# A change to a kernel

A Trainium2 kernel in Tile. Each change is traced through the code before it is run; then its result is given, and at the end why.

## The inputs

From the reference program:

~~~python
D_MODEL = 1024
BATCH = 1
SEQ = 1024
DEPTH = 1
N_BRANCH = 4
MIX_WIDTH = D_MODEL // 4
S5_GROUP_CH = 16
S5_GROUPS = MIX_WIDTH // S5_GROUP_CH
S5_STATE = 64
SGU_CHUNK = 128
SGU_GROUPS = MIX_WIDTH // 64
DN_HEAD_DIM = 64
DN_HEADS = MIX_WIDTH // DN_HEAD_DIM
DN_CONV = 4
DN_CHUNK = 64
DIFF_V_DIM = 64
DIFF_HEADS = MIX_WIDTH // DIFF_V_DIM
DIFF_QK_DIM = DIFF_V_DIM // 2
ATTN_BLOCK = 128
D_FF = 2816
FFN_CONV = 3
EPS = 1e-6
IN_SIZES = (
    MIX_WIDTH,
    2 * MIX_WIDTH,
    3 * MIX_WIDTH,
    MIX_WIDTH,
    DN_HEADS,
    DN_HEADS,
    MIX_WIDTH,
    MIX_WIDTH,
    MIX_WIDTH,
    N_BRANCH * D_MODEL,
)
N_IN = sum(IN_SIZES)
IN_SPLITS = tuple(int(s) for s in np.cumsum(IN_SIZES)[:-1])
kernel_name = 'hybrid_parallel_gated_block'
_first_inputs = setup_inputs
_narrow_inputs = setup_inputs
~~~

The reference program's inputs, by name, type and shape:

~~~text
x: float32 [1, 1024, 1024]
norm_mix_g: float32 [1, 1024]
w_in: float32 [1, 1024, 6664]
s5_lam_re: float32 [1, 16, 64]
s5_lam_im: float32 [1, 16, 64]
s5_log_step: float32 [1, 16]
s5_b_re: float32 [1, 16, 64, 16]
s5_b_im: float32 [1, 16, 64, 16]
s5_c_re: float32 [1, 16, 16, 64]
s5_c_im: float32 [1, 16, 16, 64]
s5_d: float32 [1, 256]
s5_w_glu: float32 [1, 256, 256]
s5_b_glu: float32 [1, 256]
sgu_norm_g: float32 [1, 256]
sgu_w_s: float32 [1, 4, 128, 128]
sgu_b_s: float32 [1, 4, 128]
dn_conv_w: float32 [1, 4, 768]
dn_a_log: float32 [1, 4]
dn_dt_bias: float32 [1, 4]
dn_norm_g: float32 [1, 64]
diff_lq1: float32 [1, 32]
diff_lk1: float32 [1, 32]
diff_lq2: float32 [1, 32]
diff_lk2: float32 [1, 32]
diff_norm_g: float32 [1, 64]
w_br_s5: float32 [1, 256, 1024]
w_br_sgu: float32 [1, 256, 1024]
w_br_dn: float32 [1, 256, 1024]
w_br_diff: float32 [1, 256, 1024]
w_out: float32 [1, 1024, 1024]
norm_ffn_g: float32 [1, 1024]
ffn_w_up: float32 [1, 1024, 5632]
ffn_conv_w: float32 [1, 3, 5632]
ffn_conv_b: float32 [1, 5632]
ffn_w_down: float32 [1, 2816, 1024]
norm_final_g: float32 [1024]
~~~

## The kernel

This version passes the check below. Parts that the changes do not touch are left out, as marked.

~~~python
import itertools
import math
from contextlib import ExitStack
import numpy as np
import concourse.bass as bass
import concourse.tile as tile
from concourse import mybir
from concourse._compat import with_exitstack
F32 = mybir.dt.float32
F32R = mybir.dt.float32r
BF16 = mybir.dt.bfloat16
I32 = mybir.dt.int32
AF = mybir.ActivationFunctionType
ALU = mybir.AluOpType
AX = mybir.AxisListType
PSUM = bass.MemoryType.PSUM
DRAM = bass.MemoryType.DRAM
P = 128
L = 1024
NK = 8
EPS = 1e-6
NEG = -1.0e30
GELU_C = math.sqrt(2.0 / math.pi)
LAM_INIT = 0.8 - 0.6 * math.exp(-0.3 * 0)
N_FF = 22
S5_G = 16
S5_NG = 2
SLOPES = [2.0 ** (-8.0 * (h + 1) / 4) for h in range(4)]
B_S5, B_SGU, B_DN, B_Z, B_DQ, B_DK, B_DV, B_GATE = 0, 2, 6, 12, 14, 16, 18, 20
# ... lines 30 to 51 left out
def alibi_rows():
    t = np.arange(L)
    k = np.zeros((9, L), np.float32)
    k[0] = t % 128
    q = np.zeros((4, 9, L), np.float32)
    for j in range(8):
        k[1 + j] = t // 128 == j
        for h in range(4):
            q[h, 1 + j] = -SLOPES[h] * 128.0 * (t // 128 - j)
    for h in range(4):
        q[h, 0] = SLOPES[h]
    return k, q
class Builder:
    def __init__(self, ctx, tc, a, out):
        self.ctx, self.tc, self.nc, self.a, self.out = ctx, tc, tc.nc, a, out
        self.n = 0
        self.owed = 0.0
        self.lo_pool = False
        self.queue = iter(())
    def pool(self, stack, name, bufs=1, space=None, side=None):
        kw = {} if space is None else {"space": space}
        if side is not None:
            kw["side"] = side
        return stack.enter_context(self.tc.tile_pool(name=name, bufs=bufs, **kw))
    def mark(self, name):
        self.fill(FILL.get(name, 0.0))
    def fill(self, us):
        self.owed += us
        while self.owed > 0.0:
            with self.tc.high_priority(offset=-BEHIND):
                got = next(self.queue, None)
            if got is None:
                self.owed = 0.0
                break
            self.owed -= got
    def t(self, pool, shape, dt=F32, tag=None, bufs=None):
        self.n += 1
        kw = {} if bufs is None else {"bufs": bufs}
        return pool.tile(list(shape), dt, tag=tag, name=f"{tag}_{self.n}", **kw)
    def psums(self, stack, name, **bufs):
        self.pp = self.pool(stack, name, space=PSUM)
        self.pb = bufs
    def ps(self, tag="ps"):
        if tag not in self.pb:
            tag = "ps"
        return self.t(self.pp, [P, L if tag == "p2" else 512], F32, tag, self.pb[tag])
    def copy_to(self, eng, out, in_):
        if eng is self.nc.scalar:
            eng.copy(out, in_)
        else:
            eng.tensor_copy(out, in_)
    def split(self, hi, lo, src, e_hi=None, e_lo=None):
        self.copy_to(e_hi or self.nc.scalar, hi, src)
        (e_lo or self.nc.vector).tensor_tensor(lo, src, hi.bitcast(F32), op=ALU.subtract)
    def load_block(self, src, e_hi=None, e_lo=None, n=8, tag="w", step=8, bufs=(2, 2)):
        raw = self.t(self.wp, [P, 8, 128], F32, tag + "raw", bufs[0])
        self.nc.sync.dma_start(raw[:, :n, :], src)
        out = []
        for k0 in range(0, n, step):
            m = min(step, n - k0)
            hi = self.t(self.wp, [P, step, 128], F32R, tag + "hi", bufs[1])
            lo = self.t(self.wp, [P, step, 128], F32R, tag + "lo", bufs[1])
            self.split(hi[:, :m, :], lo[:, :m, :], raw[:, k0:k0 + m, :], e_hi, e_lo)
            out += [(hi[:, k, :], lo[:, k, :]) for k in range(m)]
        return out
    def mm3(self, out, pairs):
        n, last = 0, 3 * len(pairs) - 1
        for wh, wl, xh, xl in pairs:
            for w, x in ((wh, xh), (wl, xh), (wh, xl)):
                self.nc.tensor.matmul(out, w, x, start=n == 0, stop=n == last)
                n += 1
    def dense(self, w, x, evac, ps=None, width=L):
        for a in range(0, width, 512):
            s = slice(a, a + 512)
            o = ps() if ps else self.ps("pd")
            self.mm3(o, [(wh, wl, x[0][:, k, s], x[1][:, k, s]) for k, (wh, wl) in enumerate(w)])
            evac(s, o)
    def project(self, blk, evac, gate=False):
        e_lo = self.nc.gpsimd
        if gate:
            w = self.load_block(self.a["w_in"][blk], e_lo=e_lo, tag="g", step=4, bufs=(1, 2))
            ps = lambda: self.t(self.pg, [P, 512], F32, "pg", 2)
        else:
            w = self.load_block(self.a["w_in"][blk], e_lo=e_lo if self.lo_pool else None, step=4, bufs=(1, 3))
            ps = None
        self.dense(w, (self.h_hi, self.h_lo), evac, ps)
    def scaled(self, out, ps, s, sc=None):
        r = self.rt[:ps.shape[0], s]
        if sc is None:
            self.nc.vector.tensor_tensor(out, ps, r, op=ALU.mult)
        else:
            self.nc.vector.scalar_tensor_tensor(out, ps, sc, r, op0=ALU.mult, op1=ALU.mult)
    def rsqrt(self, pool, v, shape, tag):
        nc = self.nc
        y = self.t(pool, shape, F32, tag + "y")
        a = self.t(pool, shape, F32, tag + "a")
        nc.vector.tensor_scalar(a.bitcast(I32), v.bitcast(I32), 1, None, op0=ALU.logical_shift_right)
        nc.vector.tensor_scalar(y.bitcast(I32), a.bitcast(I32), -1.0, float(0x5F3759DF), op0=ALU.mult, op1=ALU.add)
        for _ in range(3):
            nc.vector.tensor_tensor(a, y, y, op=ALU.mult)
            nc.vector.scalar_tensor_tensor(a, a, -0.5, v, op0=ALU.mult, op1=ALU.mult)
            nc.vector.scalar_tensor_tensor(y, a, 1.5, y, op0=ALU.add, op1=ALU.mult)
        return y
# ... lines 155 to 169 left out
    def sincos_small(self, pool, th, shape, tag):
# ... lines 171 to 201 left out
        return t1, t2
    def norm_split(self, pool, x, g, hi, lo, ssq, first, e_add):
        nc = self.nc
        nc.scalar.activation(hi, x, AF.Copy, scale=g)
        nc.vector.scalar_tensor_tensor(lo, x, g, hi.bitcast(F32), op0=ALU.mult, op1=ALU.subtract)
        if first:
            nc.scalar.activation(ssq, x, AF.Square)
        else:
            sq = self.t(pool, ssq.shape, F32, "rms_sq", 2)
            nc.scalar.activation(sq, x, AF.Square)
            e_add.tensor_tensor(ssq, ssq, sq, op=ALU.add)
    def rms_scale(self, out, ssq, pool):
        n = out.shape[1]
        ps = self.ps()
        self.nc.tensor.matmul(ps[:, :n], self.mean_w, ssq, start=True, stop=True)
        self.rsqrt_act(out, ps[:, :n], 1.0, pool)
    def rsqrt_act(self, out, ps, sc, pool, tag="rms_t", bufs=1):
        nc = self.nc
        am = self.t(pool, [P, 2, out.shape[1]], F32, tag, bufs)
        a, m = am[:, 0], am[:, 1]
        nc.vector.tensor_scalar(m, ps, sc, EPS, op0=ALU.mult, op1=ALU.add)
        nc.scalar.activation(a, m, AF.Ln)
        nc.scalar.activation(out, a, AF.Exp, scale=-0.5)
        nc.vector.tensor_tensor(a, out, out, op=ALU.mult)
        nc.vector.scalar_tensor_tensor(a, a, -0.5, m, op0=ALU.mult, op1=ALU.mult)
        nc.vector.scalar_tensor_tensor(out, a, 1.5, out, op0=ALU.add, op1=ALU.mult)
    def setup(self):
        nc, tc, ctx = self.nc, self.tc, self.ctx
        self.cp = self.pool(ctx, "const", side="left")
        self.dp = self.pool(ctx, "dram", space=DRAM)
        self.c = self.t(self.cp, [P, C_END], F32, "consts")
        self.ident = self.c[:, C_ID:C_ID + 128]
        self.mean_w = self.t(self.cp, [P, 128], F32, "meanw")
        nc.vector.memset(self.mean_w, 1.0 / 1024)
        self.eps_col = self.t(self.cp, [P, 1], F32, "epscol")
        nc.vector.memset(self.eps_col, EPS)
        self.cols = self.t(self.cp, [P, self.a["cols"].shape[1]], F32, "cols")
        self.rt = self.t(self.cp, [P, L], F32, "rt")
    def col(self, name, n=None):
        o, w = COLS[name]
        return self.cols[:, o:o + w]
# ... lines 243 to 262 left out
    def dn_scalars(self, keep, pool):
# ... lines 264 to 289 left out
        S = [P, 8, 4]
# ... lines 291 to 322 left out
        G = self.t(cp, [P, 2, 8, 4], F32, "G")
# ... lines 324 to 330 left out
    def conv(self, c, t, s, halo, w, b=None):
# ... lines 332 to 344 left out
        if s.start == 0:
            nc.vector.tensor_copy(halo, t[:, 512 - n:512])
    def dn_conv(self, pool, blk, tag):
        nc = self.nc
        cw = self.col("dn_conv_w")[:, 4 * blk:4 * blk + 4]
        c = self.t(pool, [P, L], F32, tag)
        halo = self.t(pool, [P, 3], F32, "halo", 2)
        def evac(s, ps):
            t = self.t(pool, [P, 512], F32, "silt", 1)
            self.scaled(t, ps, s)
            self.conv(c, t, s, halo, cw)
            nc.scalar.activation(t, c[:, s], AF.Tanh, scale=0.5)
            nc.vector.scalar_tensor_tensor(c[:, s], t, 1.0, c[:, s], op0=ALU.add, op1=ALU.mult)
        self.project(B_DN + blk, evac)
        return c
    def dn_convs(self, pool, pr):
        return [self.dn_conv(pool, b, tag) for b, tag in ((pr, "sq"), (2 + pr, "sk"), (4 + pr, "sv"))]
    def to_tokens(self, src, f):
        pt = self.ps()
        for i in range(4):
            m = 4 * f + i
            self.nc.tensor.transpose(pt[:, 128 * i:128 * i + 128], src[:, 128 * m:128 * m + 128], self.ident)
        return pt
    def dn_pair(self, pool, pr, src):
        nc = self.nc
        v = nc.vector
        sq, sk, sv = src
        self.mark("tok")
        S = [P, 8, 2]
# ... lines 374 to 401 left out
        qh = self.t(pool, [P, 6, 8, 2], F32R, "qtyh")
# ... lines 403 to 406 left out
        sc = self.t(pool, [P, 3, 8, 2], F32, "sc3")
# ... lines 408 to 420 left out
        def row(i):
            src = (pt if i < 4 else pt2)[0:32, 128 * (i % 4):128 * (i % 4) + 128]
            r = self.t(pool, [32, 8, 128], F32R, "row", 2)
            v.tensor_tensor(r, src.unsqueeze(1).to_broadcast([32, 8, 128]), delta.unsqueeze(2).to_broadcast([32, 8, 128]), op=ALU.mult)
            return r.rearrange("p m t -> p (m t)")
        def spread(sel, r, f):
            ps = self.ps()
            nc.tensor.matmul(ps, self.sel[0:32, 128 * sel:128 * sel + 128], r[:, 512 * f:512 * f + 512], start=True, stop=True)
            return ps
# ... lines 430 to 448 left out
        E = self.t(pool, [P, 2, 8, 128], F32, "E")
        LT = self.t(pool, [P, 2, 8, 128], F32, "LT")
# ... lines 451 to 473 left out
        AT = E
# ... lines 475 to 479 left out
        X = self.t(pool, [64, 32, 32], F32, "row", 2)
# ... lines 481 to 506 left out
        for hh in range(2):
            for f in range(2):
# ... lines 509 to 517 left out
                for i, m in enumerate(ms):
                    nc.tensor.matmul(p2[:, 128 * i:128 * i + 128], LT16[:, 8 * hh + m, :], y[:, 128 * i:128 * i + 128], start=True, stop=True)
                nc.scalar.copy(w, p2)
                p3 = self.ps()
                for i, m in enumerate(ms):
                    nc.tensor.matmul(p3[:, 128 * i:128 * i + 128], Di[:, 8 * hh + m, :], w[:, 128 * i:128 * i + 128], start=True, stop=True)
                v.tensor_tensor(rk_tile[:, sl, :, hh, :], y.rearrange("p (m a d) -> p m a d", m=4, a=2),
                                p3.rearrange("p (m a d) -> p m a d", m=4, a=2), op=ALU.subtract)
        self.mark("wT")
        for f in range(2):
            pt = self.ps()
            sl = slice(4 * f, 4 * f + 4)
            for i in range(4):
                nc.tensor.transpose(pt[:, 128 * i:128 * i + 128], rk_tile[:, 4 * f + i, 1].rearrange("p h d -> p (h d)"), self.ident)
# ... lines 532 to 538 left out
        for ch in range(16):
            self.mark("chunk")
            m, hf = ch // 2, ch % 2
            rows, other = slice(64 * hf, 64 * hf + 64), slice(64 - 64 * hf, 128 - 64 * hf)
            u = rk_tile[rows, m, 0].rearrange("p h d -> p (h d)")
            p1 = self.ps()
            nc.tensor.matmul(p1[:, 0:128], wq[:, m, 128 * hf:128 * hf + 128], St, start=True, stop=True)
            v.tensor_tensor(u, u, p1[rows, 0:128], op=ALU.subtract)
            nc.scalar.copy(o[rows, m, :], p1[other, 0:128])
            p2 = self.ps()
            nc.tensor.matmul(p2[:, 0:128], kdec[rows, m].rearrange("p h d -> p (h d)"), u, start=True, stop=True)
            for hh in range(2):
                hp = slice(64 * hh, 64 * hh + 64)
                v.scalar_tensor_tensor(St[hp, hp], St[hp, hp], gl[hp, ch:ch + 1], p2[hp, hp], op0=ALU.mult, op1=ALU.add)
        self.mark("av")
        for f in range(2):
            ps = self.ps()
            for i in range(4):
                for hh in range(2):
                    c0 = 128 * i + 64 * hh
                    nc.tensor.matmul(ps[:, c0:c0 + 64], AT[:, hh, 4 * f + i, :], rk_tile[:, 4 * f + i, 0, hh, :], start=True, stop=True)
            sl = slice(4 * f, 4 * f + 4)
            v.tensor_tensor(o[:, sl, :], o[:, sl, :], ps.rearrange("p (m d) -> p m d", m=4), op=ALU.add)
        o4 = o.rearrange("p m (h d) -> p m h d", h=2)
# ... lines 563 to 571 left out
        def gate_z(s, ps):
            t = self.t(pool, [P, 512], F32, "silt", 1)
            self.scaled(zs[:, s], ps, s, 0.5)
            nc.scalar.activation(t, zs[:, s], AF.Tanh)
            v.scalar_tensor_tensor(zs[:, s], t, 1.0, zs[:, s], op0=ALU.add, op1=ALU.mult)
        self.project(B_Z + pr, gate_z)
        y = self.t(pool, [P, L], F32, "row", 2)
        for f in range(2):
            s = slice(512 * f, 512 * f + 512)
            pt = self.to_tokens(o.rearrange("p m d -> p (m d)"), f)
            v.scalar_tensor_tensor(y[:, s], pt, self.col("dn_norm_g"), zs[:, s], op0=ALU.mult, op1=ALU.mult)
        nc.sync.dma_start(self.ydram[2][:, pr, :], y)
        return ahead
    def gelu2(self, pool, out, src, tag, n=L):
        nc = self.nc
        t = self.t(pool, [P, n], F32, tag, 1)
        nc.scalar.activation(t, src, AF.Square)
        nc.vector.tensor_scalar(t, t, 0.044715 * GELU_C, GELU_C, op0=ALU.mult, op1=ALU.add)
        nc.vector.tensor_tensor(t, t, src, op=ALU.mult)
        nc.scalar.activation(t, t, AF.Tanh)
        nc.vector.scalar_tensor_tensor(out, t, 1.0, src, op0=ALU.add, op1=ALU.mult)
    def sgu(self):
        with ExitStack() as st:
            yield from self.sgu_in(self.pool(st, "sgu", side="right"))
    def sgu_in(self, pool):
        nc = self.nc
        v = nc.vector
        ws = self.t(pool, [P, 4, 128], F32, "ws")
        nc.sync.dma_start(ws, self.a["sgu_w"])
        tri = self.t(pool, [P, 128], F32, "tri")
        nc.sync.dma_start(tri, self.a["tri"])
        nc.gpsimd.tensor_tensor(ws, ws, tri.unsqueeze(1).to_broadcast([P, 4, 128]), op=ALU.mult)
        bs = self.t(pool, [P, 2, 128], F32, "bs")
        nc.sync.dma_start(bs, self.a["sgu_b"])
        gv, gu = [], []
        def gelu(g):
            def evac(s, ps):
                self.scaled(g[:, s], ps, s)
                self.gelu2(pool, g[:, s], g[:, s], "gt", 512)
            return evac
        for b in range(2):
            g = self.t(pool, [P, L], F32, f"gv{b}")
            self.project(B_SGU + 2 + b, gelu(g))
            gv.append(g)
            yield 10.4
        vt = self.t(pool, [P, 8, 256], F32, "vt")
        st = self.t(pool, [P, 8, 6], F32, "bnst")
        mv = self.t(pool, [P, 8, 2], F32, "bnmv")
        for m2 in range(4):
            pt = self.ps()
            for i in range(2):
                m = 2 * m2 + i
                for b in range(2):
                    c0 = 256 * i + 128 * b
                    nc.tensor.transpose(pt[:, c0:c0 + 128], gv[b][:, 128 * m:128 * m + 128], self.ident)
            nc.scalar.copy(vt[:, 2 * m2:2 * m2 + 2, :], pt.rearrange("p (m c) -> p m c", m=2))
            for i in range(2):
                m = 2 * m2 + i
                v.bn_stats(st[:, m, :], vt[:, m, :])
                v.bn_aggr(mv[:, m, :], st[:, m, :])
            yield 0.5
        va = self.t(pool, [P, 8], F32, "lnv")
        v.tensor_scalar(va, mv[:, :, 1], 1.0, 4 * EPS, op0=ALU.mult, op1=ALU.add)
        rs = self.rsqrt(pool, va, [P, 8], "lnr")
        for m in range(8):
            v.tensor_scalar(vt[:, m, :], vt[:, m, :], mv[:, m, 0:1], rs[:, m:m + 1], op0=ALU.subtract, op1=ALU.mult)
        for b in range(2):
            g = self.t(pool, [P, L], F32, f"gv{b}")
            self.project(B_SGU + b, gelu(g))
            gu.append(g)
            yield 10.4
        for b in range(2):
            for f in range(2):
                ps = self.ps()
                for i in range(4):
                    for h in range(2):
                        g = 2 * b + h
                        nc.tensor.matmul(ps[64 * h:64 * h + 64, 128 * i:128 * i + 128], vt[:, 4 * f + i, 64 * g:64 * g + 64], ws[:, g, :], start=True, stop=True)
                s = slice(512 * f, 512 * f + 512)
                t = self.t(pool, [P, 4, 128], F32, "gt", 1)
                v.scalar_tensor_tensor(t, ps.rearrange("p (n t) -> p n t", n=4), self.col("sgu_norm_g")[:, b:b + 1],
                                       bs[:, b, :].unsqueeze(1).to_broadcast([P, 4, 128]), op0=ALU.mult, op1=ALU.add)
                v.scalar_tensor_tensor(gu[b][:, s], t.rearrange("p n t -> p (n t)"), 0.5, gu[b][:, s], op0=ALU.mult, op1=ALU.mult)
            nc.sync.dma_start(self.ydram[1][:, b, :], gu[b])
            yield 3.5
    def diff(self, pool):
        nc = self.nc
        v = nc.vector
        lq = self.t(pool, [P, 2, 2, 32], F32, "lq")
        nc.sync.dma_start(lq, self.a["diff_l"])
        lp = self.t(pool, [P, 2, 32], F32, "lp")
        ls = self.t(pool, [P, 2], F32, "ls")
        v.tensor_tensor(lp, lq[:, 0], lq[:, 1], op=ALU.mult)
        v.tensor_reduce(ls, lp, axis=AX.X, op=ALU.add)
        le = self.exp_small(pool, ls, [P, 2], "le")
        nlam = self.t(pool, [P, 1], F32, "nlam")
        v.tensor_tensor(nlam, le[:, 1:2], le[:, 0:1], op=ALU.subtract)
        v.tensor_scalar(nlam, nlam, -LAM_INIT, None, op0=ALU.add)
        idb = self.t(pool, [P, 128], BF16, "idb")
        cmb = self.t(pool, [P, 128], BF16, "cmb")
        v.tensor_copy(idb, self.ident)
        v.tensor_copy(cmb, self.c[:, C_CAUSAL:C_CAUSAL + 128])
        vh = self.t(pool, [P, 8, 4, 128], F32R, "vhl")
        for b in range(2):
            vf = self.t(pool, [P, L], F32, "qkf", 1)
            self.project(B_DV + b, lambda s, ps: self.scaled(vf[:, s], ps, s))
            for f in range(2):
                pt = self.to_tokens(vf, f).rearrange("p (m h d) -> p m h d", m=4, h=2)
                sl = slice(4 * f, 4 * f + 4)
                hi = vh[:, sl, 2 * b:2 * b + 2, 0:64]
                nc.scalar.copy(hi, pt)
                v.tensor_tensor(vh[:, sl, 2 * b:2 * b + 2, 64:128], pt, hi.bitcast(F32), op=ALU.subtract)
        self.lo_pool = True
        stk = [self.diff_prep(pool, 0)]
        for h in range(4):
            b, hl = divmod(h, 2)
            if hl == 0:
                ob = self.t(pool, [P, L], F32, "ob", 1)
            self.diff_head(pool, h, stk[b], hl, vh, nlam, idb, cmb, ob)
            if h == 0:
                stk.append(self.diff_prep(pool, 1))
            if hl:
                self.diff_norm(pool, b, ob)
    def diff_prep(self, pool, b):
        nc = self.nc
        v = nc.vector
        stk = {}
        for w, blk, sc in (("q", B_DQ + b, 32.0 ** -0.5), ("k", B_DK + b, None)):
            f32 = self.t(pool, [P, L], F32, "qkf", 1)
            hi = self.t(pool, [P, L], F32R, "qkh", 1)
            lo = self.t(pool, [P, L], F32R, "qkl", 1)
            def evac(s, ps):
                self.scaled(f32[:, s], ps, s, sc)
                self.split(hi[:, s], lo[:, s], f32[:, s], nc.scalar, nc.gpsimd)
            self.project(blk, evac)
            for hm in range(4):
                s = self.t(pool, [105, L], F32R, f"stk{w}{hm}", 1)
                g = self.t(pool, [105, L], F32, "stg", 1)
                r = slice(32 * hm, 32 * hm + 32)
                parts = (hi, hi, lo) if w == "q" else (hi, lo, hi)
                for i, x in enumerate(parts):
                    nc.sync.dma_start(g[32 * i:32 * i + 32, :], x[r, :].bitcast(F32))
                nc.sync.dma_start(g[96:105, :], self.a["alibi_q"][2 * b + hm // 2] if w == "q" else self.a["alibi_k"])
                nc.scalar.copy(s, g)
                stk[w, hm] = s
        return stk
    def diff_norm(self, pool, b, ob):
        nc = self.nc
        v = nc.vector
        y = self.t(pool, [P, L], F32, "qkf", 1)
        for f in range(2):
            s = slice(512 * f, 512 * f + 512)
            sq = self.t(pool, [P, 512], F32, "stg", 1)
            nc.scalar.activation(sq, ob[:, s], AF.Square)
            ps = self.ps()
            nc.tensor.matmul(ps, self.c[:, C_BLK64:C_BLK64 + 128], sq, start=True, stop=True)
            r = self.t(pool, [P, 512], F32, "qkl", 1)
            self.rsqrt_act(r, ps, 1.0 / 64, pool, "qkh", 1)
            v.tensor_tensor(r, r, ob[:, s], op=ALU.mult)
            v.tensor_scalar(y[:, s], r, self.col("diff_norm_g"), 1.0 - LAM_INIT, op0=ALU.mult, op1=ALU.mult)
        nc.sync.dma_start(self.ydram[3][:, b, :], y)
    def diff_head(self, pool, h, stk, hl, vh, nlam, idb, cmb, ob):
        nc = self.nc
        v = nc.vector
        for j in range(4):
            tiles = []
            for g in range((2 * j + 5) // 4):
                tiles.append((self.t(pool, [P, 4, 256], F32R, "pth", 2), self.t(pool, [P, 4, 256], F32R, "ptl", 2)))
            for i in (2 * j, 2 * j + 1):
                nk = 128 * (i + 1)
                sums = self.t(pool, [P, 2], F32, "dsum", 2)
                mx = self.t(pool, [P, 2], F32, "dmx", 2)
                pm = [self.t(pool, [P, L], F32, f"p{mp}", 2) for mp in range(2)]
                if i < 4:
                    both = self.ps("p2")
                    sc = [both[:, 0:nk], both[:, 512:512 + nk]]
                else:
                    sc = [None, None]
                for mp in range(2):
                    q, k = stk["q", 2 * hl + mp], stk["k", 2 * hl + mp]
                    if i >= 4:
                        sc[mp] = self.ps("p2")[:, 0:nk]
                    for k0 in range(0, nk, 512):
                        k1 = min(k0 + 512, nk)
                        diag = k1 == nk
                        nc.tensor.matmul(sc[mp][:, k0:k1], q[:, 128 * i:128 * i + 128], k[:, k0:k1], start=True, stop=not diag)
                        if diag:
                            nc.tensor.matmul(sc[mp][:, nk - 128:nk], idb, cmb, start=False, stop=True)
                    if i >= 4:
                        v.tensor_reduce(mx[:, mp:mp + 1], sc[mp], axis=AX.X, op=ALU.max, negate=True)
                    elif mp:
                        v.tensor_reduce(mx, both.rearrange("p (a k) -> p a k", a=2)[:, :, 0:nk], axis=AX.X, op=ALU.max, negate=True)
                for mp in range(2):
                    nc.scalar.activation(pm[mp][:, 0:nk], sc[mp], AF.Exp, bias=mx[:, mp:mp + 1], accum_out=sums[:, mp:mp + 1])
                rl = self.t(pool, [P, 2], F32, "drl", 2)
                v.reciprocal(rl, sums)
                v.tensor_tensor(rl[:, 1:2], rl[:, 1:2], nlam, op=ALU.mult)
                p0, p1 = pm
                v.tensor_scalar(p0[:, 0:nk], p0[:, 0:nk], rl[:, 0:1], None, op0=ALU.mult)
                v.scalar_tensor_tensor(p0[:, 0:nk], p1[:, 0:nk], rl[:, 1:2], p0[:, 0:nk], op0=ALU.mult, op1=ALU.add)
                c = slice(128 * (i % 2), 128 * (i % 2) + 128)
                for g in range(i // 4 + 1):
                    n = min(4, i + 1 - 4 * g)
# ... lines 775 to 778 left out
                    p3 = pt[:, 0:128 * n].rearrange("p (k t) -> p k t", t=128)
                    hi, lo = tiles[g][0][:, 0:n, c], tiles[g][1][:, 0:n, c]
                    nc.scalar.copy(hi, p3)
                    v.tensor_tensor(lo, p3, hi.bitcast(F32), op=ALU.subtract)
            last = 2 * j + 1
            po = self.ps()
            for kb in range(last + 1):
                c0 = 128 if kb == last else 0
                for x in tiles[kb // 4]:
                    nc.tensor.matmul(po[:, c0:256], vh[:, kb, h, :], x[:, kb % 4, c0:256],
                                     start=kb == 0 and x is tiles[0][0], stop=kb == last and x is tiles[kb // 4][1])
            t = self.t(pool, [64, 256], F32, "pvt", 1)
            nc.scalar.copy(t, po[64:128, 0:256])
            v.tensor_tensor(ob[64 * hl:64 * hl + 64, 256 * j:256 * j + 256], po[0:64, 0:256], t, op=ALU.add)
    def s5_params(self, pool, keep):
        nc = self.nc
        v = nc.vector
        S = [P, S5_G]
        raw = self.t(pool, [P, 3, S5_G], F32, "s5raw")
        nc.sync.dma_start(raw, self.a["s5_lam"])
        bc = self.t(keep, [P, 4, S5_G, 16], F32, "s5bc")
        nc.sync.dma_start(bc, self.a["s5_bc"])
        lr, li = raw[:, 0], raw[:, 1]
        step = self.exp_small(pool, raw[:, 2], S, "se")
# ... lines 803 to 805 left out
        er = self.exp_small(pool, x, S, "sr")
        ct, stn = self.sincos_small(pool, th, S, "sc")
        pr, pi = self.t(keep, [P, S5_G, 9], F32, "s5pr"), self.t(keep, [P, S5_G, 9], F32, "s5pi")
        t1, t2 = self.t(pool, [P, S5_G, 4], F32, "s5t1"), self.t(pool, [P, S5_G, 4], F32, "s5t2")
# ... lines 810 to 861 left out
        for n in (16, 8):
# ... lines 863 to 866 left out
            while m < n:
                sh = [P, S5_G, m]
                cr, ci = sr.unsqueeze(2).to_broadcast(sh), si.unsqueeze(2).to_broadcast(sh)
                t1, t2 = (self.t(pool, [P, S5_G, 8], F32, f"s5v{i}")[:, :, 0:m] for i in range(2))
                lo, hi = slice(0, m), slice(m, 2 * m)
                v.tensor_tensor(t1, tr[:, :, lo], cr, op=ALU.mult)
                v.tensor_tensor(t2, ti[:, :, lo], ci, op=ALU.mult)
# ... lines 874 to 881 left out
    def csquare(self, pool, re, im, shape, tag, tmp):
        v = self.nc.vector
        tr, ti = self.t(pool, shape, F32, tag + "r"), self.t(pool, shape, F32, tag + "i")
        v.tensor_tensor(tmp, im, im, op=ALU.mult)
        v.tensor_tensor(tr, re, re, op=ALU.mult)
        v.tensor_tensor(tr, tr, tmp, op=ALU.subtract)
        v.scalar_tensor_tensor(ti, re, 2.0, im, op0=ALU.mult, op1=ALU.mult)
        return tr, ti
    def s5_groups(self, pool, g0, NG, udram, zdram):
# ... lines 891 to 894 left out
        U = self.t(pool, [P, NG, 128], F32, "U")
# ... lines 896 to 899 left out
        def table(src1, src2, p0, n, step, sign, tag, eng):
            sh = [P, NG, n, 16]
            w = self.t(pool, [P, NG, n, 16], F32, tag)
            t = self.t(pool, [P, NG, n, 16], F32, "s5tt")
            if step < 0:
                ra, ia = pr[:, :, p0::-1], pi[:, :, p0::-1]
            else:
                ra, ia = pr[:, :, p0:p0 + n], pi[:, :, p0:p0 + n]
            eng.tensor_tensor(w, ra.unsqueeze(3).to_broadcast(sh), src1.unsqueeze(2).to_broadcast(sh), op=ALU.mult)
            eng.tensor_tensor(t, ia.unsqueeze(3).to_broadcast(sh), src2.unsqueeze(2).to_broadcast(sh), op=ALU.mult)
            eng.tensor_tensor(w, w, t, op=ALU.add if sign > 0 else ALU.subtract)
            return w
# ... lines 912 to 914 left out
        NA = table(c1, c2, 0, 9, 1, 1, "NA", v)
        NB = table(c2, c1, 0, 9, 1, -1, "NB", v)
        wt = []
        for W, tag, sc in ((W1, "sF", 1.0), (W2, "sG", -1.0)):
# ... lines 919 to 927 left out
        K = self.t(pool, [16, NG, 8, 16], F32, "sH")
# ... lines 929 to 933 left out
        M = self.t(pool, [P, NG, 128], F32, "M")
# ... lines 935 to 938 left out
        CT, ST = self.t(pool, [P, NG, 128], F32, "sA"), self.t(pool, [P, NG, 128], F32, "sB")
        tt = self.t(pool, [P, NG, 128], F32, "s5tt")
        lr, li, hr, hi = (x[:, gs, :] for x in p["ph"])
        sh = [P, NG, 8, 16]
        v4 = lambda x: x.rearrange("p g (a b) -> p g a b", a=8)
        lr, li = (x.unsqueeze(2).to_broadcast(sh) for x in (lr, li))
        hr, hi = (x.unsqueeze(3).to_broadcast(sh) for x in (hr, hi))
        g_.tensor_tensor(v4(CT), lr, hr, op=ALU.mult)
        g_.tensor_tensor(v4(tt), li, hi, op=ALU.mult)
        g_.tensor_tensor(CT, CT, tt, op=ALU.subtract)
        g_.tensor_tensor(v4(ST), lr, hi, op=ALU.mult)
        g_.tensor_tensor(v4(tt), li, hr, op=ALU.mult)
        g_.tensor_tensor(ST, ST, tt, op=ALU.add)
        dec = self.t(pool, [P, NG, 128], F32, "sH")
        v.tensor_copy(dec, p["r8"][:, gs].unsqueeze(2).to_broadcast([P, NG, 128]))
        v.memset(dec[:, :, 0:1], 0.0)
        yield 0.5
        z = self.t(pool, [P, NG, 128], F32, "zin")
        z2 = self.t(pool, [P, NG, 128], F32, "zin2")
        for x, tab, dst in ((wt[0], CT, z), (wt[1], ST, z2)):
            pv = self.ps()
            for g in range(NG):
                nc.tensor.matmul(pv[:, 128 * g:128 * g + 128], x[:, g, :], U[:, g, :], start=True, stop=True)
            v.tensor_tensor(dst, pv[:, 0:128 * NG].rearrange("p (g c) -> p g c", g=NG), tab, op=ALU.mult)
        v.tensor_tensor(z, z, z2, op=ALU.add)
# ... lines 964 to 969 left out
        py = self.ps()
        for g in range(NG):
            o = py[:, 128 * g:128 * g + 128]
            nc.tensor.matmul(o, M[:, g, :], U[:, g, :], start=True, stop=False)
            nc.tensor.matmul(o, NA[:, g, 1:9, :].rearrange("p t h -> p (t h)"), P1[:, g, :], start=False, stop=False)
            nc.tensor.matmul(o, NB[:, g, 1:9, :].rearrange("p t h -> p (t h)"), P2[:, g, :], start=False, stop=True)
        y = self.t(pool, [P, NG, 128], F32, "zin")
        self.gelu2(pool, y.rearrange(f), py[:, 0:128 * NG], "zin2", 128 * NG)
        zd = zdram.rearrange("(g h) t c -> h g t c", h=16)
        for t in range(8):
            nc.sync.dma_start(zd[:, gs, t, :], y[16 * t:16 * t + 16])
    def s5(self):
        nc = self.nc
        v = nc.vector
        NG = S5_NG
        udram = self.t(self.dp, [256, 8, 128], F32, "s5u")
        zdram = self.t(self.dp, [256, 8, 128], F32, "s5z")
        for b in range(2):
            with ExitStack() as st:
                u = self.t(self.pool(st, "s5u", side="right"), [P, 8, 128], F32, "u")
                def evac(s, ps):
                    c = slice(s.start // 8, s.stop // 8)
                    v.tensor_tensor(u[:, :, c], ps.rearrange("p (c t) -> p t c", t=8), self.rt[:, s].rearrange("p (c t) -> p t c", t=8), op=ALU.mult)
                self.project(B_S5 + b, evac)
                nc.sync.dma_start(udram[128 * b:128 * b + 128], u)
            yield 10.4
        with ExitStack() as st:
            keep = self.pool(st, "s5k", side="right")
            with ExitStack() as st2:
                self.s5_params(self.pool(st2, "s5p", side="right"), keep)
            yield 0.1
            pool = self.pool(st, "s5", side="right")
            for g0 in range(0, S5_G, NG):
                yield from self.s5_groups(pool, g0, NG, udram, zdram)
                yield 1.5
        with ExitStack() as st:
            pool = self.pool(st, "s5b", side="right")
            w = self.load_block(self.a["s5_glu"], n=4, step=4, bufs=(1, 3))
            hb = self.t(pool, [P, 2], F32, "glb")
            v.tensor_scalar(hb, self.col("s5_b_glu"), 0.5, None, op0=ALU.mult)
            ys = [self.t(pool, [P, L], F32, f"gly{b}") for b in range(2)]
            for f in range(4):
                z = self.t(pool, [P, 2, 256], F32, "z")
                zh, zl = self.t(pool, [P, 2, 256], F32R, "zh"), self.t(pool, [P, 2, 256], F32R, "zl")
                ts = slice(2 * f, 2 * f + 2)
                for b in range(2):
                    nc.sync.dma_start(z[:, b, :], zdram[128 * b:128 * b + 128, ts, :].rearrange("p t c -> p (t c)"))
                    self.split(zh[:, b, :], zl[:, b, :], z[:, b, :], nc.scalar, nc.gpsimd)
                for b in range(2):
                    ps = self.ps()[:, 0:256]
                    self.mm3(ps, [(*w[2 * k + b], zh[:, k, :], zl[:, k, :]) for k in range(2)])
                    t = self.t(pool, [P, 256], F32, "glt", 2)
                    nc.scalar.activation(t, ps, AF.Tanh, bias=hb[:, b:b + 1], scale=0.25)
                    v.tensor_scalar(t, t, 0.25, 0.25, op0=ALU.mult, op1=ALU.add)
                    v.tensor_tensor(ys[b].rearrange("p (c t) -> p t c", t=8)[:, ts, :], t.rearrange("p (t c) -> p t c", t=2),
                                    z[:, b, :].rearrange("p (t c) -> p t c", t=2), op=ALU.mult)
                yield 1.3
            for b in range(2):
                nc.sync.dma_start(self.ydram[0][:, b, :], ys[b])
    def gate(self, i):
        nc = self.nc
        def evac(s, ps):
            t = self.t(self.gp, [P, 512], F32, "gate", 3)
            self.scaled(t, ps, s)
            nc.scalar.activation(t, t, AF.Tanh, scale=0.5)
            nc.sync.dma_start(self.gdram[i][:, s], t)
        self.project(B_GATE + i, evac, gate=True)
    def merge(self, mp, mh, ml):
        nc = self.nc
        v = nc.vector
        with ExitStack() as st:
            pool = self.pool(st, "merge", side="right")
            acc = [self.t(mp, [P, L], F32, f"mg{c}") for c in range(8)]
            for b in range(4):
                yf = self.t(pool, [P, 2, L], F32, "yf", 1)
                yh, yl = self.t(pool, [P, 2, L], F32R, "yh", 2), self.t(pool, [P, 2, L], F32R, "yl", 2)
                nc.sync.dma_start(yf, self.ydram[b])
                for k in range(2):
                    self.split(yh[:, k, :], yl[:, k, :], yf[:, k, :], nc.scalar, nc.gpsimd)
                w = None
                for c in range(8):
                    if c % 4 == 0:
                        w = self.load_block(self.a["w_br"][b, c // 4])
                    g = self.t(pool, [P, L], F32, "gld", 2)
                    nc.sync.dma_start(g, self.gdram[8 * b + c])
                    def evac(s, ps):
                        if b == 0:
                            v.scalar_tensor_tensor(acc[c][:, s], g[:, s], 1.0, ps, op0=ALU.add, op1=ALU.mult)
                        else:
                            v.scalar_tensor_tensor(g[:, s], g[:, s], 1.0, ps, op0=ALU.add, op1=ALU.mult)
                            (v if (b + c) % 2 or b == 3 else nc.gpsimd).tensor_tensor(acc[c][:, s], acc[c][:, s], g[:, s], op=ALU.add)
                        if b == 3:
                            self.split(mh[:, c, s], ml[:, c, s], acc[c][:, s], nc.scalar, nc.gpsimd if c % 2 else v)
                    self.dense(w[2 * (c % 4):2 * (c % 4) + 2], (yh, yl), evac)
    def build(self):
        nc, ctx = self.nc, self.ctx
        self.setup()
        self.ydram = self.branch_buffers()
        self.gdram = self.t(self.dp, [32, P, L], F32, "gates")
        with ExitStack() as s0:
            self.wp = self.pool(s0, "w", side="left")
            self.gp = self.pool(s0, "gate", side="left")
            hp = self.pool(s0, "h", side="left")
            self.h_hi = self.t(hp, [P, NK, L], F32R, "hhi")
            self.h_lo = self.t(hp, [P, NK, L], F32R, "hlo")
            self.pg = self.pool(s0, "psumg", space=PSUM)
            with ExitStack() as s1:
                self.psums(s1, "psuma", pd=2, ps=4)
                self.norm_in()
                with ExitStack() as s2:
                    dn = self.pool(s2, "dn", side="right")
                    if "dn" in PARTS:
                        with ExitStack() as s3:
                            self.dn_scalars(dn, self.pool(s3, "dns", side="right"))
                    rest = itertools.chain(self.s5() if "s5" in PARTS else (), self.sgu() if "sgu" in PARTS else ())
                    self.queue = rest
                    if "dn" in PARTS:
                        src = self.dn_convs(dn, 0)
                        for pr in range(2):
                            src = self.dn_pair(dn, pr, src)
                    for _ in rest:
                        pass
            with ExitStack() as s1:
                self.psums(s1, "psumb", p2=2, ps=2)
                if "diff" in PARTS:
                    self.diff(self.pool(s1, "diff", side="right"))
            if "ffn" not in PARTS:
                return
            for i in range(32):
                self.gate(i)
        mp = self.pool(ctx, "mg", side="right")
        self.wp = self.pool(ctx, "w2", side="left")
        self.psums(ctx, "psumc", pd=4, ps=4)
        with ExitStack() as s0:
            pool = self.pool(s0, "mhl", side="left")
            mh, ml = self.t(pool, [P, NK, L], F32R, "mh"), self.t(pool, [P, NK, L], F32R, "ml")
            self.merge(mp, mh, ml)
            x2 = self.w_out(mp, mh, ml)
        with ExitStack() as s1:
            self.ffn(s1, x2)
    def branch_buffers(self):
        return [self.t(self.dp, [P, 2, L], F32, f"ybr{b}") for b in range(4)]
    def w_out(self, mp, mh, ml):
        nc = self.nc
        v = nc.vector
        x2 = []
        self.h2p = self.pool(self.ctx, "h2", side="right")
        self.tp = self.pool(self.ctx, "tails", side="right")
        h2 = [self.t(self.h2p, [P, NK, L], F32R, n) for n in ("h2h", "h2l")]
        ssq = self.rt
        tp = self.tp
        for c in range(NK):
            x2.append(self.t(mp, [P, L], F32, f"mg{c}"))
            nc.sync.dma_start(x2[c], self.a["xT"][:, c, :])
            w = self.load_block(self.a["w_out"][c], nc.scalar, nc.gpsimd)
            g = self.col("norm_ffn_g")[:, c:c + 1]
            def evac(s, ps):
                x = x2[c][:, s]
                v.scalar_tensor_tensor(x, ps, 0.5, x, op0=ALU.mult, op1=ALU.add)
                self.norm_split(tp, x, g, h2[0][:, c, s], h2[1][:, c, s], ssq[:, s], c == 0, nc.gpsimd)
            self.dense(w, (mh, ml), evac)
        for f in range(2):
            s = slice(512 * f, 512 * f + 512)
            self.rms_scale(self.rt[:, s], ssq[:, s], tp)
        self.h_hi, self.h_lo = h2
        return x2
    def up_conv(self, pool, blk, tag):
        w = self.load_block(self.a["w_up"][blk], self.nc.scalar, self.nc.gpsimd if blk % 2 else self.nc.vector)
        cw = self.col("ffn_conv_w")[:, 3 * blk:3 * blk + 3]
        c = self.t(pool, [P, L], F32, tag, 2)
        halo = self.t(pool, [P, 2], F32, "halo", 2)
        def evac(s, ps):
            t = self.t(self.tp, [P, 512], F32, "upt", 2)
            self.scaled(t, ps, s)
            self.conv(c, t, s, halo, cw, self.col("ffn_conv_b")[:, blk:blk + 1])
        self.dense(w, (self.h_hi, self.h_lo), evac)
        return c
    def ffn(self, st, x2):
        nc = self.nc
        v = nc.vector
        gp = self.pool(st, "ffn", side="left")
        groups = [(0, 4), (4, 8), (8, 12), (12, 17), (17, 22)]
        slots = {}
        def up(i):
            val = self.up_conv(gp, i, "cv")
            gate = self.up_conv(gp, N_FF + i, "cg")
            hi, lo = self.t(gp, [P, L], F32R, "ghi", 6), self.t(gp, [P, L], F32R, "glo", 6)
            for f in range(2):
                s = slice(512 * f, 512 * f + 512)
                t = self.t(self.tp, [P, 512], F32, "upt", 2)
                nc.scalar.activation(t, gate[:, s], AF.Tanh, scale=0.5)
                v.scalar_tensor_tensor(gate[:, s], t, 1.0, gate[:, s], op0=ALU.add, op1=ALU.mult)
                v.tensor_tensor(val[:, s], val[:, s], gate[:, s], op=ALU.mult)
                self.split(hi[:, s], lo[:, s], val[:, s], nc.scalar, nc.gpsimd)
            slots[i] = hi, lo
        def down(g, finish=None):
            i0, i1 = groups[g]
            n = i1 - i0
            def part(c, s):
                w = self.load_block(self.a["w_down"][c][:, i0:i1, :], nc.scalar, nc.gpsimd, n=n)
                for a in range(s.start, s.stop, 512):
                    q = slice(a, a + 512)
                    ps = self.ps()
                    self.mm3(ps, [(*w[k], slots[i0 + k][0][:, q], slots[i0 + k][1][:, q]) for k in range(n)])
                    v.scalar_tensor_tensor(x2[c][:, q], ps, 0.5, x2[c][:, q], op0=ALU.mult, op1=ALU.add)
            if finish is None:
                for c in range(NK):
                    part(c, slice(0, L))
            else:
                for f in range(2):
                    s = slice(512 * f, 512 * f + 512)
                    finish(s, part)
        def finish(s, part):
            ssq = self.t(gp, [P, 512], F32, "cg", 2)
            for c in range(NK):
                part(c, s)
                if c == 0:
                    nc.scalar.activation(ssq, x2[c][:, s], AF.Square)
                else:
                    sq = self.t(gp, [P, 512], F32, "cv", 2)
                    nc.scalar.activation(sq, x2[c][:, s], AF.Square)
                    v.tensor_tensor(ssq, ssq, sq, op=ALU.add)
            r = self.rt[:, s]
            self.rms_scale(r, ssq, self.tp)
            for c in range(NK):
                v.scalar_tensor_tensor(x2[c][:, s], x2[c][:, s], self.col("norm_final_g")[:, c:c + 1], r, op0=ALU.mult, op1=ALU.mult)
                nc.sync.dma_start(self.out[:, c, s], x2[c][:, s])
        ready = 0
        for i in range(N_FF):
# ... lines 1199 to 1203 left out
BEHIND = 600
FILL = {"spread": 5, "gram": 5, "inv1": 10, "subst": 25, "inv2": 5, "solve": 8, "chunk": 1.6, "av": 5, "out": 5, "s5q": 5, "s5t": 10, "s5s": 12, "s5g": 10, "diff": 0.94}
PARTS = {"dn", "s5", "sgu", "diff", "ffn"}
COLS = {}
def lay_out(i):
    f = {k: np.asarray(x) for k, x in i.items()}
    w = f["w_in"][0]
    o_ab = 256 + 512 + 768 + 256
    blocks = lambda m, k: np.ascontiguousarray(m.reshape(k, P, -1, P).transpose(2, 1, 0, 3))
    main = np.concatenate([w[:, :o_ab], w[:, o_ab + 8:]], axis=1)
    a = {}
    a["consts"], a["dn_consts"], a["tri"] = constants()
    a["alibi_k"], a["alibi_q"] = alibi_rows()
    a["xT"] = f["x"][0].T.reshape(NK, P, L).transpose(1, 0, 2)
    a["w_in"] = blocks(main, 8)
    a["w_ab"] = w[:, o_ab:o_ab + 8].reshape(8, P, 8).transpose(1, 0, 2)
    a["w_out"] = blocks(f["w_out"][0], 8)
    a["w_up"] = blocks(f["ffn_w_up"][0], 8)
    a["w_down"] = blocks(f["ffn_w_down"][0], N_FF)
    a["w_br"] = np.stack([blocks(f[n][0], 2).reshape(2, 4, P, 2, P).transpose(0, 2, 1, 3, 4).reshape(2, P, 8, P)
                          for n in ("w_br_s5", "w_br_sgu", "w_br_dn", "w_br_diff")])
    a["sgu_w"] = f["sgu_w_s"][0].transpose(2, 0, 1)
    a["sgu_b"] = np.repeat(f["sgu_b_s"][0].reshape(2, 2, 128), 64, axis=1).transpose(1, 0, 2)
    l = np.stack([np.stack([f["diff_lq1"][0], f["diff_lq2"][0]]), np.stack([f["diff_lk1"][0], f["diff_lk2"][0]])])
    a["diff_l"] = np.broadcast_to(l, (P, 2, 2, 32))
    two = lambda x, y: np.concatenate([x, y], axis=0)
    lr, li, ls = f["s5_lam_re"][0].T, f["s5_lam_im"][0].T, np.broadcast_to(f["s5_log_step"][0], (P, S5_G))
    a["s5_lam"] = np.stack([two(lr, lr), two(li, li), ls], axis=1)
    br, bi = f["s5_b_re"][0].transpose(1, 0, 2), f["s5_b_im"][0].transpose(1, 0, 2)
    cr, ci = f["s5_c_re"][0].transpose(2, 0, 1), f["s5_c_im"][0].transpose(2, 0, 1)
    a["s5_bc"] = np.stack([two(br, bi), two(bi, br), two(cr, ci), two(ci, cr)], axis=1)
    a["s5_glu"] = f["s5_w_glu"][0].reshape(2, P, 2, P).transpose(1, 0, 2, 3).reshape(P, 4, P)
    chunks = lambda x: x.reshape(-1, P).T
    taps = lambda x: x.reshape(x.shape[0], -1, P).transpose(2, 1, 0).reshape(P, -1)
    rows = lambda x: np.broadcast_to(x, (P, x.shape[0]))
    d = f["s5_d"][0].reshape(S5_G, 16).T
    cols = {
        "norm_mix_g": chunks(f["norm_mix_g"][0]), "norm_ffn_g": chunks(f["norm_ffn_g"][0]),
        "norm_final_g": chunks(f["norm_final_g"]), "dn_conv_w": taps(f["dn_conv_w"][0]),
        "dn_norm_g": np.tile(f["dn_norm_g"][0], 2)[:, None], "diff_norm_g": np.tile(f["diff_norm_g"][0], 2)[:, None],
        "sgu_norm_g": chunks(f["sgu_norm_g"][0]), "s5_b_glu": chunks(f["s5_b_glu"][0]), "s5_d": np.tile(d, (8, 1)),
        "dt_bias": rows(f["dn_dt_bias"][0]), "a_log": rows(f["dn_a_log"][0]),
        "ffn_conv_w": taps(f["ffn_conv_w"][0]), "ffn_conv_b": chunks(f["ffn_conv_b"][0]),
    }
    o = 0
    for n, x in cols.items():
        COLS[n] = (o, x.shape[1])
        o += x.shape[1]
    a["cols"] = np.concatenate(list(cols.values()), axis=1)
    return {k: np.ascontiguousarray(x) for k, x in a.items()}
@with_exitstack
def tile_hybrid_block(ctx, tc, a, out):
    Builder(ctx, tc, a, out).build()
def kernel(**inputs):
    import concourse.bacc as bacc
    from concourse.bass_utils import run_bass_kernel_spmd
    nc = bacc.Bacc("TRN2", target_bir_lowering=False, num_devices=1)
    arrays = {f"in_{k}_dram": x for k, x in lay_out(inputs).items()}
    args = {n[3:-5]: nc.dram_tensor(n, x.shape, mybir.dt.from_np(x.dtype), kind="ExternalInput").ap() for n, x in arrays.items()}
    out = nc.dram_tensor("out_0_dram", (P, NK, L), F32, kind="ExternalOutput").ap()
    with tile.TileContext(nc) as tc:
        tile_hybrid_block(tc, args, out)
    r = run_bass_kernel_spmd(nc, [arrays], core_ids=[0])
    got = r.results[0]["out_0_dram"]
    return np.ascontiguousarray(got.transpose(2, 1, 0).reshape(1, L, 1024))
~~~

## The check

Each version is built for the chip and then run in the instruction-level simulator with its race detector on. The run must end, and the outputs must be finite and agree with the reference within bounds. A version can fail by a data race, a semaphore race, a deadlock, NaN or inf, wrong values, a read of memory that it has not written, or a refusal by the build. The simulator fills memory that was never written with NaN and refuses most reads of bytes that still belong to an earlier tile. Tile gives a tile its slot at its first write; tiles of one tag take their slots in the order in which the code first writes them, while other ready work may be reordered; a deadlock over slots is found when the kernel is built.

## Change 1, to the kernel above

~~~diff
--- before.py
+++ after.py
@@ -654,6 +654,32 @@
                 v.scalar_tensor_tensor(gu[b][:, s], t.rearrange("p n t -> p (n t)"), 0.5, gu[b][:, s], op0=ALU.mult, op1=ALU.mult)
             nc.sync.dma_start(self.ydram[1][:, b, :], gu[b])
             yield 3.5
+    def diff_in(self):
+        nc = self.nc
+        self.qkdram = {}
+        self.vdram = []
+        with ExitStack() as st:
+            pool = self.pool(st, "dqk", side="right")
+            for w, blk in (("q", B_DQ), ("k", B_DK), ("v", B_DV), ("v", B_DV + 1), ("q", B_DQ + 1), ("k", B_DK + 1)):
+                b = blk % 2
+                if w == "v":
+                    d = self.t(self.dp, [P, L], F32, f"dv{b}")
+                    self.vdram.append(d)
+                else:
+                    d = self.t(self.dp, [2, P, L], F32, f"dq{w}{b}")
+                    self.qkdram[w, b] = d
+                def evac(s, ps):
+                    f = self.t(pool, [P, 512], F32, "qf", 2)
+                    self.scaled(f, ps, s, 32.0 ** -0.5 if w == "q" else None)
+                    if w == "v":
+                        nc.sync.dma_start(d[:, s], f)
+                        return
+                    hi, lo = self.t(pool, [P, 512], F32R, "qh", 2), self.t(pool, [P, 512], F32R, "ql", 2)
+                    self.split(hi, lo, f, nc.scalar, nc.gpsimd)
+                    nc.sync.dma_start(d[0][:, s], hi.bitcast(F32))
+                    nc.sync.dma_start(d[1][:, s], lo.bitcast(F32))
+                self.project(blk, evac)
+                yield 10.4
     def diff(self, pool):
         nc = self.nc
         v = nc.vector
@@ -674,7 +700,7 @@
         vh = self.t(pool, [P, 8, 4, 128], F32R, "vhl")
         for b in range(2):
             vf = self.t(pool, [P, L], F32, "qkf", 1)
-            self.project(B_DV + b, lambda s, ps: self.scaled(vf[:, s], ps, s))
+            nc.sync.dma_start(vf, self.vdram[b])
             for f in range(2):
                 pt = self.to_tokens(vf, f).rearrange("p (m h d) -> p m h d", m=4, h=2)
                 sl = slice(4 * f, 4 * f + 4)
@@ -696,21 +722,14 @@
         nc = self.nc
         v = nc.vector
         stk = {}
-        for w, blk, sc in (("q", B_DQ + b, 32.0 ** -0.5), ("k", B_DK + b, None)):
-            f32 = self.t(pool, [P, L], F32, "qkf", 1)
-            hi = self.t(pool, [P, L], F32R, "qkh", 1)
-            lo = self.t(pool, [P, L], F32R, "qkl", 1)
-            def evac(s, ps):
-                self.scaled(f32[:, s], ps, s, sc)
-                self.split(hi[:, s], lo[:, s], f32[:, s], nc.scalar, nc.gpsimd)
-            self.project(blk, evac)
+        for w in "qk":
+            hl = self.qkdram[w, b]
+            parts = (0, 0, 1) if w == "q" else (0, 1, 0)
             for hm in range(4):
                 s = self.t(pool, [105, L], F32R, f"stk{w}{hm}", 1)
-                g = self.t(pool, [105, L], F32, "stg", 1)
-                r = slice(32 * hm, 32 * hm + 32)
-                parts = (hi, hi, lo) if w == "q" else (hi, lo, hi)
+                g = self.t(pool, [105, L], F32, "stg", 2)
                 for i, x in enumerate(parts):
-                    nc.sync.dma_start(g[32 * i:32 * i + 32, :], x[r, :].bitcast(F32))
+                    nc.sync.dma_start(g[32 * i:32 * i + 32, :], hl[x][32 * hm:32 * hm + 32, :])
                 nc.sync.dma_start(g[96:105, :], self.a["alibi_q"][2 * b + hm // 2] if w == "q" else self.a["alibi_k"])
                 nc.scalar.copy(s, g)
                 stk[w, hm] = s
@@ -721,12 +740,12 @@
         y = self.t(pool, [P, L], F32, "qkf", 1)
         for f in range(2):
             s = slice(512 * f, 512 * f + 512)
-            sq = self.t(pool, [P, 512], F32, "stg", 1)
+            sq = self.t(pool, [P, 512], F32, "dnr", 1)
             nc.scalar.activation(sq, ob[:, s], AF.Square)
             ps = self.ps()
             nc.tensor.matmul(ps, self.c[:, C_BLK64:C_BLK64 + 128], sq, start=True, stop=True)
-            r = self.t(pool, [P, 512], F32, "qkl", 1)
-            self.rsqrt_act(r, ps, 1.0 / 64, pool, "qkh", 1)
+            r = self.t(pool, [P, 512], F32, "dnr", 1)
+            self.rsqrt_act(r, ps, 1.0 / 64, pool, "dnt", 1)
             v.tensor_tensor(r, r, ob[:, s], op=ALU.mult)
             v.tensor_scalar(y[:, s], r, self.col("diff_norm_g"), 1.0 - LAM_INIT, op0=ALU.mult, op1=ALU.mult)
         nc.sync.dma_start(self.ydram[3][:, b, :], y)
@@ -1081,7 +1100,7 @@
                     if "dn" in PARTS:
                         with ExitStack() as s3:
                             self.dn_scalars(dn, self.pool(s3, "dns", side="right"))
-                    rest = itertools.chain(self.s5() if "s5" in PARTS else (), self.sgu() if "sgu" in PARTS else ())
+                    rest = itertools.chain(self.s5() if "s5" in PARTS else (), self.diff_in() if "diff" in PARTS else (), self.sgu() if "sgu" in PARTS else ())
                     self.queue = rest
                     if "dn" in PARTS:
                         src = self.dn_convs(dn, 0)
~~~

### Trace

1. The diff, hunk by hunk.
   - New `diff_in`: a generator with right-side pool `dqk` (tags `qf`, `qh`, `ql`, 2 slots of [P,512]) and six DRAM tiles in `dp` (`dv0`, `dv1`, `dqq0`, `dqk0`, `dqq1`, `dqk1`).
   - `diff`: `vf` (tag `qkf`) is loaded by DMA from `vdram[b]`, not projected.
   - `diff_prep`: projections and tags `qkh`/`qkl` go. `stg` goes from 1 to 2 slots and is filled from `qkdram`.
   - `diff_norm`: `sq` and `r` take tag `dnr` (1 slot). The `rsqrt_act` scratch takes tag `dnt` (1 slot).
   - `build`: `diff_in` is chained between `s5` and `sgu`.

2. Are the indices and names right? `B_DQ, B_DK, B_DV` are 14, 16, 18, all even, so `blk % 2` is 0 for the base and 1 for base+1. The order is q0, k0, v0, v1, q1, k1. `vdram.append(d)` therefore stores v0 at 0 and v1 at 1, as `self.vdram[b]` expects. Every `qkdram[w, b]` key exists for `w in "qk"`, b = 0, 1.

3. Does the closure `evac` see later values of `w` and `d`? It is called inside `self.project(blk, evac)`, before `yield 10.4` and before the loop moves on. The `w` inside `project` is that method's own local. Each trip writes its own tile under its own scale.

4. Are the queued generators exhausted before `diff` reads? `fill` takes some items, and `for _ in rest: pass` takes the rest before `psuma` closes and `self.diff(...)` is called. Its `except`-free path sets `self.qkdram` and `self.vdram` at the first item. Both halves s = 0:512 and 512:1024 of each d are written. The DRAM tiles come from `dp`, as `gdram` does, so Tile sees the write and the later read and orders the load on the store's semaphore. Stale DRAM is excluded by that tracking.

5. Are the operands legal? `scaled` on vector reads PSUM. `split` has scalar copying f to hi and gpsimd subtracting in SBUF only, so no GpSimd PSUM access arises. The DMAs go SBUF to DRAM with `hi.bitcast(F32)`, equal dtypes and no cast, issued from sync. In `diff_prep`, `hl[x][32*hm:32*hm+32, :]` is [32,1024] into g rows 0–31, 32–63, 64–95. Rows 96–104 come from alibi, so all 105 rows are written. The parts (0,0,1) and (0,1,0) reproduce (hi,hi,lo) and (hi,lo,hi).

6. Slot waits in `dqk`: a middle trip (k0, second half) holds one `qf`, one `qh` and one `ql`, each freed by its DMA. At most one of each is live in program order, against two slots. PSUM comes from `pd` (2 slots in `psuma`) and is freed by `scaled`.

7. Can `dnr` with one slot deadlock? `sq` is read last by the matmul into ps. `r` is first written by `activation(out, a, AF.Exp, ...)`, after that matmul through ps, m and a. So r waits only on work already ahead of it. For f=1, the new `sq` waits for `tensor_scalar(y[:, s], r, ...)`. `dnt` holds one `am` at a time.

8. Can `stg` with two slots deadlock against `stk`? `diff_prep(pool, 1)` stands after head 0. Its new `stkq2` must wait for head 1's reads of the old one, so the g tiles of hm=2 and hm=3 fill both slots and the k tiles wait. Head 1 uses `stk[0]` tiles already written and takes no `stg`. `diff_norm(0)` now uses `dnr`/`dnt`/`qkf`, which prep 1 no longer touches. Head 1 can proceed and free `stkq2`; no cycle in the printed lines.

9. Is there room? Bytes per partition while `diff` is open, first its own pool:
   - `vhl` 8·4·128·4 = 16384; `qkf` 4096; `ob` 4096; eight `stk` 32768.
   - `pth` and `ptl` 2·4096 each = 16384; `p0` and `p1` 2·4096 each = 16384; `pvt` 1024.
   - `lq` 512, `lp` 256, `idb` 256, `cmb` 256; `ls`, `nlam`, `dsum`, `dmx`, `drl` 60 unpadded.
   - `stg` 2·4096 = 8192; `dnr` 2048; `dnt` 2·512·4 = 4096.
   - Sum: 106812. `exp_small` scratch is left out and can only add.

10. Left-side pools open at that time:
   - `w`: `wraw` 4096, `whi` 3·2048, `wlo` 3·2048, `graw` 4096, `ghi` 2·2048, `glo` 2·2048 = 28672.
   - `gate` 3·2048 = 6144; `hhi` and `hlo` 2·32768 = 65536. Together 100352.
   - `const`: `rt` 4096, `meanw` 512, `epscol` 4. `cols` is 8+8+8+24+1+1+2+2+16+4+4+132+44 = 254 columns = 1016. `consts` holds at least ident, causal and blk64, 3·128·4 = 1536 (the definition of `C_END` is left out). At least 7164.

11. Total at least 106812 + 100352 + 7164 = 214328. The Trainium skill's SBUF page gives 224 KiB active less 16 KiB of DMA-descriptor scratch, about 208 KiB = 212992. The excess is at least 1336 bytes.

12. Does that sum contradict the passing version? There `qkh`, `qkl` and `stg` took 3·4096 = 12288, with sq, r and am inside them. Now `stg`, `dnr` and `dnt` take 14336. The change adds 2048, so the earlier total is at least 212280, which fits under 212992 by at most 712. The removed `diff` projections free no `w` slots, since `project` is still called with tag `w` in that pool. The two counts agree with a kernel that was nearly full.

13. Could pools overlap to save this? `w`, `gate` and `h` stay open until `s0` ends, after the gates, and `const`, entered on `ctx`, stays open longer. `dn` closes with `s2` before, so it does not count. `dqk` (6·2048 = 12288) is smaller than `sgu`, whose gv0, gv1 and vt alone take 16384, so that phase does not grow its peak from these lines.

14. Weighing: dataflow, ordering and slot waits trace clean. The one fault found is space: 2 KiB more in the `diff` pool beside a left side that leaves under 1 KiB. Pool placement happens at build, so the likely result is a refusal for lack of SBUF. The remaining doubt is the exact byte limit the allocator applies, since the stated figure is approximate.

Verdict before the run: the build refuses it (chance of passing: 21 in 100).

### Result

The version was refused by the build.

~~~text
ValueError: Not enough space for pool "diff" with 104.65625 kb per partition, max_allocated=0 in MemoryType.SB. There was 102.78125 kb per partition left
  Pool allocated at kernel.py:75
  line 1284, in kernel: tile_hybrid_block(tc, args, out)
~~~

## Trying a fix

Steps 9 to 12 found this: pool "diff" asks for 104.65625 kb with 102.78125 kb left, 1920 bytes short. The change's own tag `dnt` adds 4096. Its scratch can share `p0`, whose two slots have that size, so `stg` keeps the second slot the change wanted.

~~~diff
--- before.py
+++ after.py
@@ -746,5 +746,5 @@
             nc.tensor.matmul(ps, self.c[:, C_BLK64:C_BLK64 + 128], sq, start=True, stop=True)
             r = self.t(pool, [P, 512], F32, "dnr", 1)
-            self.rsqrt_act(r, ps, 1.0 / 64, pool, "dnt", 1)
+            self.rsqrt_act(r, ps, 1.0 / 64, pool, "p0", 2)
             v.tensor_tensor(r, r, ob[:, s], op=ALU.mult)
             v.tensor_scalar(y[:, s], r, self.col("diff_norm_g"), 1.0 - LAM_INIT, op0=ALU.mult, op1=ALU.mult)
~~~

Without `dnt` the pool falls to 100.65625 kb, leaving 2.125 kb. The scratch [P, 2, 512] fills a `p0` slot exactly. Its writes wait for head 1's or head 3's last `p0` readers, which never wait for the norm, and head 2 follows the norm in code order, so no slot cycle appears. What remains is a fault hidden behind the refusal, such as a deadlock through left-out lines; passing looks likely. Chance of passing: 86 in 100.

The patched version passed the check.

The run confirms that the overflow is gone and no hidden fault showed; nothing was run on a chip. The patch cures the fault for the check. It gives up the scratch's own slot: head 2's first two `p0` tiles now wait for `diff_norm(0)`'s scratches. So "never wait for the norm" holds for each head's own norm only; head 3 comes after those waits. All the rest of the change stays. The last readers of `p0` in a head stand in lines 775 to 778, which are left out, so the claim about them rests on lines not shown and on the run that passed.

## Why change 1 failed

A pool opens at build only if its tags' slots together fit beside the pools still open; that rule is the builder's, from the message, and the sizes come from the code. The earlier version was protected because `diff_norm` borrowed the slots of `qkh`, `qkl` and `stg`. The change's net growth of 2048 bytes puts the earlier pool at 105120 bytes, only 128 under the space left. The left-side pools did not change: the `w` tags are still used by other calls of `project`.

On a chip. The build refuses this version, so no program exists and nothing reaches a chip.

The trace in hindsight. The verdict before the run was right. Steps 9 to 12 decided it: the pool sum, the left-side sum and the growth of 2048 bytes. Step 9's 106812 bytes is a stated lower bound; the message gives 107168, the 356 more being likely padding and the left-out `exp_small` scratch. Step 10 left `C_END` open and step 11 rested on an approximate limit; the message settles that doubt. Step 12's slack of "at most 712" was 128. Step 6 is wrong that `qf` is freed by its DMA in a k0 trip: there no DMA reads `f`, and the copy and the subtraction in `split` free it; only the v trips store `f` itself. This does not change its count of slots. The slot waits that steps 7 and 8 cleared held in the patched version, with the scratch moved to `p0`.

To carry over. When a change gives tiles that borrowed another tag's slots a tag of their own, or raises a tag's slots, in a pool nearly filling SBUF, add up the net bytes per partition against what the other open pools leave.
